# A change to a kernel

A Trainium2 kernel in raw Bass. Each change is traced through the code before it is run; then its result is given, and at the end why.

## The inputs

From the reference program:

~~~python
D_MODEL = 2048
BATCH = 1
SEQ = 256
DEPTH = 1
DEC_BATCH = 8
DEC_SEQ = 16
PAST_LEN = 256
CHUNK = 64
N_HEADS = 16
HEAD_DIM = 64
ATTN_W = N_HEADS * HEAD_DIM
POOL_WINDOWS = (2, 4, 8, 16)
POOL_GROUPS = 4
POOL_W = 1024
POOL_GW = POOL_W // POOL_GROUPS
POOL_OUT_GW = D_MODEL // POOL_GROUPS
POOL_HIST = 15
D_FF = 4 * D_MODEL
Q_BLOCK = 128
EPS = 1e-6
SCALE = HEAD_DIM ** -0.5
OFF_Q = 0
OFF_K = OFF_Q + ATTN_W
OFF_V = OFF_K + ATTN_W
OFF_F = OFF_V + ATTN_W
OFF_U = OFF_F + N_HEADS
OFF_GA = OFF_U + POOL_W
OFF_GB = OFF_GA + D_MODEL
IN_W = OFF_GB + D_MODEL
kernel_name = "fox_pool_gated_streaming_encoder"
_drawn_inputs = setup_inputs
def setup_inputs(seed: int = 0) -> dict:
    key = jax.random.key(seed)
    ks = jax.random.split(key, 24)
    f32 = jnp.float32
    nrm = lambda k, s, sc: jax.random.normal(k, s, f32) * sc
    gain = lambda k: 1.0 + 0.1 * jax.random.normal(k, (DEPTH, D_MODEL), f32)
    return {
        "x_prompt": nrm(ks[0], (BATCH, SEQ, D_MODEL), 1.0),
        "x_sample": nrm(ks[1], (DEC_BATCH, DEC_SEQ, D_MODEL), 1.0),
        "cache_k": nrm(ks[2], (DEPTH, DEC_BATCH, PAST_LEN, N_HEADS, HEAD_DIM), 1.0),
        "cache_v": nrm(ks[3], (DEPTH, DEC_BATCH, PAST_LEN, N_HEADS, HEAD_DIM), 1.0),
        "cache_logf": jax.nn.log_sigmoid(3.0 + nrm(ks[4], (DEPTH, DEC_BATCH, PAST_LEN, N_HEADS), 1.0)),
        "state_pool": nrm(ks[5], (DEPTH, DEC_BATCH, POOL_HIST, POOL_W), 1.0),
        "g_mix_pre": gain(ks[6]),
        "w_in": nrm(ks[7], (DEPTH, D_MODEL, IN_W), D_MODEL ** -0.5),
        "b_f": 3.0 + nrm(ks[8], (DEPTH, N_HEADS), 0.1),
        "w_attn_up": nrm(ks[9], (DEPTH, ATTN_W, D_MODEL), ATTN_W ** -0.5),
        "w_pool": nrm(ks[10], (DEPTH, POOL_GROUPS, POOL_GW, POOL_OUT_GW), POOL_GW ** -0.5),
        "pool_scale": gain(ks[11]),
        "w_out": nrm(ks[12], (DEPTH, D_MODEL, D_MODEL), D_MODEL ** -0.5),
        "g_mix_post": gain(ks[13]),
        "g_ffn_pre": gain(ks[14]),
        "w_ff1": nrm(ks[15], (DEPTH, D_MODEL, D_FF), D_MODEL ** -0.5),
        "w_ff2": nrm(ks[16], (DEPTH, D_FF, D_MODEL), D_FF ** -0.5),
        "g_ffn_post": gain(ks[17]),
    }
def setup_inputs(seed=0):
    import zlib
    import numpy as np
    out = dict(_drawn_inputs(seed))
    spreads = {}
    factors = {}
    for name, (base, spread) in spreads.items():
        noise = np.random.default_rng([zlib.crc32(name.encode()), seed]).standard_normal(out[name].shape)
        drawn = base * np.exp(spread * noise) if base else spread * noise
        out[name] = __import__('jax').numpy.asarray(drawn.astype(out[name].dtype))
    for name, factor in factors.items():
        out[name] = (out[name] * factor).astype(out[name].dtype)
    return out
~~~

## The kernel

This version passes the check below. Parts that the changes do not touch are left out, as marked.

~~~python
from contextlib import ExitStack
import concourse.bass as bass
from concourse import mybir
F32 = mybir.dt.float32
F32R = mybir.dt.float32r
I32 = mybir.dt.int32
ALU = mybir.AluOpType
ACT = mybir.ActivationFunctionType
P = 128
D = 2048
KD = D // P
SEQ = 256
# ... lines 13 to 15 left out
T = SEQ + BD * QS
TT = T // P
# ... lines 18 to 27 left out
DFF = 4 * D
# ... lines 29 to 33 left out
OFF_GB = OFF_GA + D
# ... lines 35 to 44 left out
U_U = 0
U_F = U_U + 8
# ... lines 47 to 50 left out
U_OUT = U_GATE + 10 * (KD // 2)
# ... lines 52 to 71 left out
Q_BANK = ({"Q1": 4, "C31": 5, "Q3": 6, "Q2": 7, "Q7": 2, "Q5": 3, "E": 0, "Q6": 1, "Q4": 4},
          {"Q1": 5, "C31": 6, "Q3": 7, "Q2": 2, "Q7": 3, "Q5": 0, "E": 1, "Q6": 4, "Q4": 5})
TOTALS = (("Q2", "Q1", "Q2", ALU.add, 0), ("Q6", "Q6", "Q1", ALU.subtract, 0), ("Q7", "Q6", "Q7", ALU.add, 2),
          ("Q1", "Q6", "Q5", ALU.add, 2), ("E", "E", "C31", ALU.subtract, 0), ("Q3", "Q1", "Q3", ALU.add, 4),
          ("Q5", "Q7", "Q5", ALU.add, 4), ("Q4", "Q4", "Q7", ALU.subtract, 3))
# ... lines 77 to 82 left out
OUT_PARTS = (((0, D // 2), (D // 2, D)), ((0, D // 2), (D // 2, D)), ((0, 768), (768, 1536), (1536, D)))
KEPT = 6
# ... lines 85 to 89 left out
def streaming_encoder(nc, x_prompt, x_sample, cache_k, cache_v, cache_logf, state_pool,
# ... lines 91 to 115 left out
    xres_dram = nc.dram_tensor("xres_dram", [TT, P, D], F32, kind="Internal").ap()
# ... lines 117 to 119 left out
    def place(name, shape, dt, offset=None):
        size = 4
        for n in shape[1:]:
            size *= n
        if offset is None:
            offset = at[0]
        at[0] = (offset + size + 31) // 32 * 32
        return nc.alloc_sbuf_tensor_at(name, shape, dt, offset=BASE + offset)
# ... lines 128 to 132 left out
    ht_hi = place("ht_hi", [P, KD, T], F32R)
    ht_lo = place("ht_lo", [P, KD, T], F32R)
    BRB = at[0]
    z_gain = place("z_gain", [P, TT, D], F32, HT)
    x_back = place("x_back", [P, TT, D], F32)
    kept_hi = place("kept_hi", [P, KEPT, UW], F32R, HT)
    kept_lo = place("kept_lo", [P, KEPT, UW], F32R)
    brb = place("brb", [P, KD, T], F32, BRB)
    xres = place("xres", [P, TT, D], F32, BRB)
    x_raw = place("x_raw", [P, XRAWS - RAWS, UW], F32, BRB)
# ... lines 143 to 149 stand in the diff
    at_hi = place("at_hi", [P, PAIRS, T], F32R)
    at_lo = place("at_lo", [P, PAIRS, T], F32R)
    END_ATT = at[0]
    ybuf = place("ybuf", [P, TT, D], F32, ATT)
    acc_a = place("acc_a", [P, 12, 512], F32, ATT)
    f_x = place("f_x", [H, T], F32, ATT)
    f_neg = place("f_neg", [H, T], F32)
    f_abs = place("f_abs", [H, T], F32)
    f_exp = place("f_exp", [H, T], F32)
    f_one = place("f_one", [H, T], F32)
# ... lines 160 to 166 left out
    gain_nat = place("gain_nat", [KD, 3, P], F32)
# ... lines 168 to 170 left out
    ident = place("ident", [P, P], F32, END_ATT)
    gains_t = place("gains_t", [P, 3, KD], F32)
# ... lines 173 to 177 left out
    ssq = place("ssq", [P, 4, TT, 4], F32)
# ... lines 179 to 193 left out
    R = (at[0] + 63) // 64 * 64
    LIMIT = nc.sbuf_usable_end - BASE
    x_sb = place("x_sb", [P, TT, D], F32, R)
# ... lines 197 to 225 left out
    mt_hi = place("mt_hi", [P, KD, T], F32R, R + 8 * KB)
    mt_lo = place("mt_lo", [P, KD, T], F32R)
    sig_b = place("sig_b", [P, KD, T], F32, R + 8 * KB)
    sig_a = place("sig_a", [P, KD, T], F32)
    junk = place("junk", [P, 512], F32)
    assert at[0] <= LIMIT
    g_post_r = place("g_post_r", [P, D], F32, R)
# ... lines 233 to 244 left out
    g_fpost_r = place("g_fpost_r", [P, D], F32)
    junk2 = place("junk2", [P, D // 2], F32, R + 24 * KB)
    junk3 = place("junk3", [P, 512], F32, R + 32 * KB)
    with ExitStack() as ctx:
        ps = ctx.enter_context(nc.psum_tensor("ps", [P, 8, 512], F32))
        def sem(name):
            return ctx.enter_context(nc.semaphore(name))
        def sems(name, n):
            return [sem(f"{name}{i}") for i in range(n)]
        G = [0, 1]
        TP = [2, 3]
        S = [4, 5, 6, 7]
        X_BANK = [4, 5, 6, 7] + [0, 1, 2, 3] * 3
        OUTER, INNER = [0, 1, 6, 7], [2, 3, 4, 5]
# ... lines 259 to 262 left out
        x_landed = sems("x_landed", TT)
        gains_landed, bf_landed = sem("gains_landed"), sem("bf_landed")
        state_landed = sem("state_landed")
        clf_landed = sem("clf_landed")
        pool_const = sem("pool_const")
        dve_const = sem("dve_const")
        sp_waited, dve_waited, pool_waited = sem("sp_waited"), sem("dve_waited"), sem("pool_waited")
        ssq_ready = sems("ssq_ready", 4)
        norm_done = sem("norm_done")
        var_ready = sems("var_ready", 4)
# ... lines 273 to 279 stand in the diff
        ht_lo_ready = sem("ht_lo_ready")
        aux_psum = sem("aux_psum")
        hist_saved, aux_saved = sem("hist_saved"), sem("aux_saved")
        f_dve = sem("f_dve")
        f_act = sem("f_act")
        fnat_psum = sem("fnat_psum")
        fnat_saved = sem("fnat_saved")
        logf_new_in = sem("logf_new_in")
        ncp_ready = sem("ncp_ready")
        ncs_ready = sem("ncs_ready")
# ... lines 290 to 385 left out
        def _(sp):
# ... lines 387 to 394 left out
            def win(k0, nk, c0, w):
                return win_v[:, k0:k0 + nk, bass.ds(c0, w)]
            sp.dma_start(gain_nat[:, 0, :], g_mix_pre.rearrange("o (k p) -> (o k) p", p=P)).then_inc(gains_landed, 16)
            for t in range(2):
                sp.dma_start(x_sb[:, t, :], xp_v[:, t, :]).then_inc(x_landed[t], 16)
            sp.dma_start(x_sb[:, 2, 0:D // 2], xs_v[:, 0:D // 2]).then_inc(x_landed[2], 16)
            sp.dma_start(x_sb[:, 2, D // 2:D], xs_v[:, D // 2:D]).then_inc(x_half_landed, 16)
# ... lines 402 to 404 left out
            pool_inputs(U_U, 512)
# ... lines 406 to 492 left out
            ready = 0
            for t in range(TT):
                for c0, c1 in OUT_PARTS[t]:
                    ready += 1
                    sp.wait_ge(out_ready, ready)
                    store_out(t, c0, c1)
            sp.wait_ge(stored, 16 * ready)
        @block.tensor
        def _(pe):
            def unit(n, more):
                pe.wait_ge(lo_ready, n + 1 + more * RAWS)
                return n % RING
            def across(n, more, bank, tiles, k0, nk, x_hi, x_lo, k_last, parts=(0, 1), banks=None):
                slot = unit(n, more)
                w = tiles * P
                if banks is None:
                    banks = [bank + c for c in range(tiles)]
                wh = w_hi[:, slot, :].rearrange("p (k w) -> p k w", w=w)
                wl = w_lo[:, slot, :].rearrange("p (k w) -> p k w", w=w)
                last = None
                for k in range(nk // 2 * parts[0], nk // 2 * (parts[-1] + 1)):
                    for c in range(tiles):
                        out = ps[:, banks[c], 0:T]
                        cols = slice(c * P, (c + 1) * P)
                        kk = k0 + k
                        pe.matmul(out, wh[:, k, cols], x_hi[:, kk, :], start=(kk == 0), stop=False)
                        pe.matmul(out, wh[:, k, cols], x_lo[:, kk, :], start=False, stop=False)
                        last = pe.matmul(out, wl[:, k, cols], x_hi[:, kk, :], start=False,
                                         stop=(kk == k_last))
                if parts[-1] == 1:
                    last.then_inc(unit_used, 1)
                return last
            def down(n, more, banks, k0, x_hi, x_lo, k_last, ended, tiles=(0, 1, 2), uses=1, kept=None):
                slot = unit(n, more)
                src_h, src_l = w_hi[:, slot, :], w_lo[:, slot, :]
                if n == C_LAST + 31:
                    src_h, src_l = end_hi[:, :], end_lo[:, :]
                elif kept is not None:
# ... lines 531 to 535 left out
                for t in tiles:
                    out = ps[:, banks[t], :]
                    rows = slice(t * P, (t + 1) * P)
                    for k in range(2):
                        kk = k0 + k
                        pe.matmul(out, x_hi[:, kk, rows], wh[:, k, :], start=(kk == 0), stop=False)
                        pe.matmul(out, x_hi[:, kk, rows], wl[:, k, :], start=False, stop=False)
                        last = pe.matmul(out, x_lo[:, kk, rows], wh[:, k, :], start=False,
                                         stop=(kk == k_last))
                    if t == TT - 1:
                        if uses:
                            last.then_inc(unit_used, uses)
                    elif k0 + 1 == k_last:
                        last.then_inc(ended, 1)
# ... lines 550 to 556 stand in the diff
                pe.transpose(ps[:, 0, 0:P], ident[:, :], ident[:, :])
            pe.wait_ge(gains_landed, 16)
            pe.transpose(ps[:, 3, 0:KD], gain_nat[:, 0, :], ident[0:KD, 0:KD]).then_inc(gain_psum, 1)
            for n in range(20):
                pe.transpose(ps[:, 0, 0:P], ident[:, :], ident[:, :])
            pe.wait_ge(gain_ready, 1)
            for t in range(TT):
# ... lines 564 to 574 stand in the diff
                        pe.wait_ge(xn_ready, TT + 1)
                    for k in (8 + 2 * q, 9 + 2 * q):
                        pe.wait_ge(ht_lo_ready, k - 3)
                        for t in range(TT):
                            turn_x(t, k)
                if q == 6:
                    pe.wait_ge(ht_lo_ready, KD)
                    pe.wait_ge(state_landed, 16)
                    for n in range(2):
                        for c in range(4):
                            last = pe.transpose(ps[:, 1 + n, c * P:c * P + BD * HIST],
                                                st_nat[:, (4 * n + c) * P:(4 * n + c + 1) * P],
                                                ident[0:BD * HIST, 0:BD * HIST])
                        last.then_inc(aux_psum, 1)
                    pe.wait_ge(clf_landed, 32)
                    for t in range(BATCH_KEYS):
                        last = pe.transpose(ps[:, 0, t * P:(t + 1) * P], clf[:, t, :], ident[:, :])
                    pe.wait_ge(gains_landed, 48)
                    for n in range(1, 3):
                        last = pe.transpose(ps[:, 0, PAST + n * KD:PAST + (n + 1) * KD], gain_nat[:, n, :],
                                            ident[0:KD, 0:KD])
                    last.then_inc(aux_psum, 1)
            for n in range(2):
                across(U_F + n, 0, 3, 1, 8 * n, 8, ht_hi, ht_lo, KD - 1)
            pe.wait_ge(u_saved, 4)
            for q in range(8):
                across(U_UB + q, 0, 4, 4, 2 * q, 2, ht_hi, ht_lo, KD - 1)
# ... lines 602 to 604 left out
            def turn_u(n):
                for c in range(4):
                    last = pe.transpose(ps[:, 6 + n, c * P:(c + 1) * P], u_new[:, 4 * n + c, :], ident[:, :])
                last.then_inc(unat_psum, 1)
            for s, g in enumerate(ORDER):
# ... lines 610 to 613 left out
                for j in range(4):
                    if s > 0:
                        pe.wait_ge([brb_act, brb_act, brb_dve, brb_dve][j], 2 * (s - 1) + 1 + j % 2)
                    for k in range(2):
                        cols = slice(j * P, (j + 1) * P)
                        kk = 2 * g + k
                        pe.matmul(ps[:, j, 0:T], wh[:, k, cols], pl_hi[:, kk, :], start=(k == 0), stop=False)
                        pe.matmul(ps[:, j, 0:T], wh[:, k, cols], pl_lo[:, kk, :], start=False, stop=False)
                        last = pe.matmul(ps[:, j, 0:T], wl[:, k, cols], pl_hi[:, kk, :], start=False,
# ... lines 623 to 626 left out
                if s == 1:
                    pe.wait_ge(u_saved, 2 * GROUPS)
                    pe.wait_ge(f_dve, 12)
                    for t in range(TT):
                        last = pe.transpose(ps[:, 7, t * H:(t + 1) * H], logf_t[:, t * P:(t + 1) * P],
                                            ident[0:H, 0:H])
                    last.then_inc(fnat_psum, 1)
                    for n in range(2):
                        for c in range(4):
                            last = pe.transpose(ps[0:QS, 4 + n, c * P:(c + 1) * P],
                                                u_p[:, 4 * n + c, HIST + SEQ - QS:HIST + SEQ], ident[:, :])
# ... lines 638 to 642 left out
            def rows_back(a, par):
                pe.wait_ge(k_saved, a + 1)
                pe.wait_ge(v_saved, a + 1)
                for x, src in ((0, kt[par]), (1, vt)):
                    if later(a):
                        pe.wait_ge(tp_free[x], a * 5)
                    for t in range(TT):
                        last = pe.transpose(ps[:, TP[x], t * P:(t + 1) * P], src[:, t * P:(t + 1) * P],
                                            ident[:, :])
# ... lines 652 to 666 left out
            def cache_keys(a, half):
                if half == 0:
                    pe.wait_ge(kc_landed, a * 16 + 16)
                for x in range(2):
                    pe.wait_ge(tp_free[x], a * 5 + 1 + half)
                    for n in range(4):
                        tile = (4 * half + 2 * x) * BATCH_KEYS + n
                        last = pe.transpose(ps[:, TP[x], n * P:(n + 1) * P], kc[:, tile, :], ident[:, :])
                    last.then_inc(tp_full[x], 1)
            def scores_sample(a, par, half):
                bank = S[2 + half]
# ... lines 678 to 685 left out
                pe.matmul(ps[:, bank, PAST:SCOL],
                          qs[par][:, 4 * half:4 * half + 4, :, :].rearrange("p b h q -> p (b h q)"),
                          kt[par][:, SEQ:T], start=True, stop=True)
                for b in range(4):
                    last = pe.matmul(ps[32 * b:32 * b + 32, bank, 0:PAST],
# ... lines 691 to 693 left out
            def turn_prompt(a):
                pe.wait_ge(prob_ready, a + 1)
                for x in range(2):
                    pe.wait_ge(tp_free[x], a * 5 + 3)
                    for n in range(3):
                        last = pe.transpose(ps[:, TP[x], n * P:(n + 1) * P], s_p[:, x, n * P:(n + 1) * P],
                                            ident[:, :])
                    last.then_inc(tp_full[x], 1)
            def turn_sample(a):
                for x in range(2):
                    pe.wait_ge(exp_ready, a * 6 + 5 + x)
                    pe.wait_ge(tp_free[x], a * 5 + 4)
                    for n in range(3):
                        last = pe.transpose(ps[:, TP[x], n * P:(n + 1) * P], s_s[:, x, n * P:(n + 1) * P],
                                            ident[:, :])
                    last.then_inc(tp_full[x], 1)
            def mix_prompt(a):
# ... lines 711 to 713 left out
                for h in range(2):
                    rows = slice(HD * h, HD * (h + 1))
# ... lines 716 to 722 left out
            def mix_sample(a):
# ... lines 724 to 727 left out
                for half in range(2):
                    cols = slice(half * P, (half + 1) * P)
                    for b in range(4):
                        for t in range(BATCH_KEYS):
                            rows = slice(32 * b, 32 * b + 32)
                            pe.matmul(ps[rows, S[1], cols],
# ... lines 734 to 736 left out
                    last = pe.matmul(ps[:, S[1], cols], pt_s[:, half, PAST:SCOL], v_nat[:, 2, :],
                                     start=False, stop=True, skip_group_check=True)
                last.then_inc(s_full[1], 1)
            def turn_out(a):
                pe.wait_ge(onat_ready, a + 1)
                pe.wait_ge(max_ready, a * 6 + 5)
                for half in range(2):
                    last = pe.transpose(ps[:, S[2], half * P:(half + 1) * P], o_nat[:, half, :], ident[:, :])
                last.then_inc(s_full[2], 1)
            def proj(n, more, hp, half, which, parts=(0, 1)):
                if half == 0 and parts[0] == 0:
# ... lines 748 to 753 left out
                bank = G[(par_of[0] + which) % 2]
                across(n, more, bank, 1, 8 * half, 8, ht_hi, ht_lo, KD - 1, parts)
# ... lines 756 to 792 left out
            def gate_a(n, more, q):
                return across(n + q, more, 0, 2, 4 * q, 4, ht_hi, ht_lo, KD - 1)
            def gate_b(n, more, jp):
                for q in range(4):
                    across(n + 4 + q, more, 2, 2, 4 * q, 4, ht_hi, ht_lo, KD - 1)
            def branch_a(n, more, jp):
                for q in range(2):
                    across(n + 8 + q, more, 4, 2, 4 * q, 4, at_hi, at_lo, PAIRS - 1)
# ... lines 801 to 832 left out
            def gate_group(n, g):
# ... lines 834 to 838 left out
                for q in range(8):
                    across(n + q, 0, 0, 4, 2 * q, 2, ht_hi, ht_lo, KD - 1, banks=mine)
# ... lines 841 to 843 left out
                for q in range(8):
                    across(n + 8 + q, 0, 0, 4, 2 * q, 2, ht_hi, ht_lo, KD - 1, banks=other)
                pe.wait_ge(ga_ready, 2 * g + 2)
                for q in range(4):
                    across(n + 16 + q, 0, 0, 4, 2 * q, 2, at_hi, at_lo, PAIRS - 1, banks=mine)
            for g in range(1, 4):
                gate_group(U_GATE + 20 * g, g)
            pe.wait_ge(gb_ready, KD // 2)
            for cg in range(3):
                if cg == 2:
                    pe.wait_ge(ssq_ready[1], 1 + TT)
                for q in range(8):
# ... lines 856 to 859 left out
                    down(U_OUT + OUT_AT[m], 0, [b, b + 1, b + 2], 2 * q, mt_hi, mt_lo, KD - 1, y_psum,
                         uses=2 if m % 4 == 3 else 1)
            def turn_h(t, g):
                for c in range(4):
                    k = 4 * g + c
                    last = pe.transpose(ps[:, TURN_BANK[t][g], c * P:(c + 1) * P], ybuf[:, t, k * P:(k + 1) * P],
                                        ident[:, :])
                last.then_inc(h2_psum, 1)
            pe.wait_ge(ssq_ready[1], 1 + 2 * TT)
            for t in range(TT):
                for q in range(8):
                    down(U_OUT + OUT_AT[24 + q], 0, [0, 1, 2], 2 * q, mt_hi, mt_lo, KD - 1, y_psum,
                         tiles=(t,), uses=2 if q == 7 else 0, kept=q if q < KEPT else None)
                    if t == TT - 1 and q < KEPT and TURN_AFTER[q] is not None:
                        if q == 1:
                            pe.wait_ge(hn_ready, 1)
                            pe.wait_ge(ssq_ready[1], 1 + 3 * TT)
# ... lines 877 to 880 left out
            for g in range(4):
                if g < 2:
                    pe.wait_ge(h2_lo_ready, g + 2)
                else:
                    pe.wait_ge(ssq_ready[1], 3 + 3 * TT)
                turn_h(1, g)
            def turn_z(t):
                pe.wait_ge(zt_ready, t + 1)
                for c in range(4):
                    last = pe.transpose(ps[:, ZT_BANK[t], c * P:(c + 1) * P], zt[:, t, c * P:(c + 1) * P],
                                        ident[:, :])
                last.then_inc(zt_psum, 1)
            def first_up():
                pe.wait_ge(h2_lo_ready, 4)
                pe.wait_ge(ssq_ready[1], 1 + 4 * TT)
                for q in range(8):
                    if q % 2 == 0:
                        pe.wait_ge(h2_lo_ready, 4 + q // 2 + 1)
                    down(U_FFN + q, 0, UP_BANK, 2 * q, ht_hi, ht_lo, KD - 1, up_psum, tiles=(0, 1))
# ... lines 900 to 904 left out
                pe.wait_ge(ssq_ready[2], 2 * TT)
                for q in range(8):
                    if q % 2 == 0:
                        pe.wait_ge(h2_lo_ready, 8 + q // 2 + 1)
                    down(U_FFN + q, 0, UP_BANK, 2 * q, ht_hi, ht_lo, KD - 1, up_psum, tiles=(2,),
# ... lines 910 to 929 left out
            def chunk(c0, lap, c):
# ... lines 931 to 934 left out
                for pr in range(4) if c0 else range(2, 4):
# ... lines 936 to 942 left out
                    for q in range(4):
                        across(cb + 4 * pr + q, more, 2 - 2 * (pr % 2), 2, 4 * q, 4,
                               ht_hi, ht_lo, KD - 1)
                    if pr == 2 and c0 == 0:
                        turn_z(2)
                if is_last:
                    for cg in range(4):
                        banks = [[4, 5, 6], [7, 0, 1]][cg % 2]
# ... lines 951 to 956 left out
                        for tiles in ((0,), (1,), (2,)) if cg == 3 else ((0, 1, 2),):
                            for q in range(4):
                                if cg == 0:
                                    pe.wait_ge(za_lo, c * 4 + (q + 1))
                                down(cb + 16 + 4 * cg + q, 0, banks, 2 * q, z_hi, z_lo,
                                     CHUNK // P - 1, o_psum, tiles)
# ... lines 963 to 994 left out
        def _(act):
            def slot(n, more):
                u = n + AHEAD
                if u >= UNITS:
                    return
                act.wait_ge(raw_landed[u % RAWS], (u // RAWS + 1) * 16 + more * 16)
                if u >= RING:
                    act.wait_ge(unit_used, u - RING + 1 + more * RAWS)
                nc.scalar.copy(w_hi[:, u % RING, :], w_raw[:, u % RAWS, :]).then_inc(hi_ready, 1)
# ... lines 1004 to 1012 stand in the diff
            def turned_hi(k):
                act.wait_ge(ht_psum, k + 1)
                nc.scalar.activation(ht_hi[:, k, :], ps[:, X_BANK[k], 0:T], ACT.Copy,
                                     scale=g_pre_t[:, k:k + 1]).then_inc(ht_hi_ready, 1)
            for t in range(TT):
                square_x(t)
            slot(-2, 0)
            act.wait_ge(gain_ready, 1)
            for k in range(4):
# ... lines 1022 to 1025 left out
            for q in range(4):
                slot(U_U + q, 0)
# ... lines 1028 to 1040 left out
            for q in range(4, 8):
                slot(U_U + q, 0)
# ... lines 1043 to 1049 left out
            act.wait_ge(unit_used, U_U + 8)
# ... lines 1051 to 1121 left out
            def out_sample(a):
                act.wait_ge(s_full[2], a * 2 + 2)
                for h in range(2):
                    rows = slice(HD * h, HD * (h + 1))
# ... lines 1126 to 1129 left out
            def queries(hp, par):
                act.wait_ge(unit_used, hp * 6 + (U_HP + 2))
                act.wait_ge(q_zero, 1)
                bank = G[par]
                for h in range(2):
                    rows = slice(HD * h, HD * (h + 1))
                    nc.scalar.mul(qp[par][rows, h, :], ps[rows, bank, 0:SEQ], SCALE)
                    last = nc.scalar.mul(qs[par][rows, :, h, :],
                                         ps[rows, bank, SEQ:T].rearrange("p (b q) -> p b q", q=QS), SCALE)
# ... lines 1139 to 1226 left out
            def sigmoid_pair(g, h, side):
                jp = 2 * g + h
                banks = (OUTER if (g % 2) ^ side else INNER)[2 * h:2 * h + 2]
                out = (sig_b if side else sig_a)[:, 2 * jp:2 * jp + 2, :]
                nc.scalar.activation(out, ps[:, banks[0]:banks[0] + 2, 0:T],
# ... lines 1232 to 1258 left out
            act.sem_inc(ssq_ready[1], 1)
# ... lines 1260 to 1273 left out
            def y_square(cg, t):
                act.wait_ge(y_saved, 3 * cg + t + 1)
                act.wait_ge(ssq_ready[1], 3 * cg + t + 1)
                nc.scalar.activation(junk[:, :], ps[:, 3 - 3 * (cg % 2) + t, :], ACT.Square,
                                     accum_out=ssq[:, 1, t, cg:cg + 1]).then_inc(ssq_ready[1], 1)
# ... lines 1279 to 1290 left out
            def x2_square(t):
                for half in range(2):
                    use = 2 * t + half
                    cols = slice(half * (D // 2), (half + 1) * (D // 2))
                    act.wait_ge(x2_ready, use + 1)
                    if use > 0:
                        act.wait_ge(ssq_ready[2], use)
                    nc.scalar.activation(ps[:, 6:8, :].rearrange("p b n -> p (b n)"), xres[:, t, cols], ACT.Square,
                                         accum_out=ssq[:, 2, t, half:half + 1]).then_inc(ssq_ready[2], 1)
            def turned_hi(t, g):
                act.wait_ge(h2_psum, t * 4 + g + 1)
                for c in range(4):
                    k = 4 * g + c
                    last = nc.scalar.activation(ht_hi[:, k, t * P:(t + 1) * P],
# ... lines 1305 to 1381 left out
            def chunk(c0, lap, c):
# ... lines 1383 to 1413 left out
                for cg in range(4):
# ... lines 1415 to 1420 left out
                    for t in range(TT):
                        use = cg * TT + t
                        act.wait_ge(o_added, c * 18 + use + 1)
                        if use > 0:
                            act.wait_ge(ssq_ready[3], use)
                        nc.scalar.activation(junk3[:, :], out_acc(t, cg), ACT.Square,
                                             accum_out=ssq[:, 3, t, cg:cg + 1]).then_inc(ssq_ready[3], 1)
# ... lines 1428 to 1435 left out
        def _(dve):
            def slot(n, more):
                u = n + AHEAD
                if u >= UNITS:
                    return
                dve.wait_ge(hi_ready, u + 1 + more * RAWS)
                nc.vector.tensor_tensor(w_lo[:, u % RING, :], w_raw[:, u % RAWS, :],
                                        f32(w_hi[:, u % RING, :]), ALU.subtract).then_inc(lo_ready, 1)
# ... lines 1444 to 1448 left out
            def norm_var(m, t0, t1, parts=1):
                total = ssq[:, m, t0:t1, 0]
                if parts > 1:
                    total = ssq_sum[:, m, t0:t1]
                    norm_step(nc.vector.tensor_reduce(total, ssq[:, m, t0:t1, 0:parts],
                                                      mybir.AxisListType.X, ALU.add))
                nc.vector.tensor_scalar(var[:, m, t0:t1], total, 1.0 / D, EPS,
                                        ALU.mult, ALU.add).then_inc(var_ready[m], 1)
            def norm_rstd(m, t0, t1, roots):
                dve.wait_ge(std_ready[m], roots)
                v, r, f = var[:, m, t0:t1], rstd[:, m, t0:t1], factor[:, m, t0:t1]
                norm_step(nc.vector.reciprocal(r, std[:, m, t0:t1]))
                if t1 - t0 == 1:
                    norm_step(nc.vector.scalar_tensor_tensor(out=f, in0=v, scalar=r, in1=r,
                                                             op0=ALU.mult, op1=ALU.mult))
                else:
                    norm_step(nc.vector.tensor_tensor(f, r, r, ALU.mult))
                    norm_step(nc.vector.tensor_tensor(f, f, v, ALU.mult))
                norm_step(nc.vector.tensor_scalar(f, f, -0.5, 1.5, ALU.mult, ALU.add))
                norm_step(nc.vector.tensor_tensor(r, r, f, ALU.mult))
            dve.wait_ge(gain_psum, 1)
            nc.vector.tensor_copy(gains_t[:, 0, :], ps[:, 3, 0:KD]).then_inc(gain_ready, 1)
            def normed_x(t, cols):
                nc.vector.tensor_scalar(x_sb[:, t, cols], x_sb[:, t, cols], rstd[:, 0, t:t + 1], None,
                                        ALU.mult).then_inc(xn_ready, 1)
            def turned_lo(k):
                dve.wait_ge(ht_hi_ready, k + 1)
# ... lines 1476 to 1499 stand in the diff
            for k in range(4, 8):
                turned_lo(k)
            for q in range(4):
                slot(U_U + q, 0)
                turned_lo(8 + 2 * q)
                turned_lo(9 + 2 * q)
            dve.wait_ge(ones_ready, 1)
            dve.sem_inc(dve_const, 1)
            dve.wait_ge(pool_const, 3)
            nc.vector.tensor_scalar(row_i[:, 1:2], row_i[:, 0:1], 5, 4, ALU.logical_shift_right,
                                    ALU.logical_shift_left).then_inc(dve_const, 1)
# ... lines 1511 to 1523 left out
            nc.vector.tensor_tensor(mask_t[:, :, :], mask_t[:, :, :], mask_new[:, :, :], ALU.add).then_inc(dve_const, 1)
            dve.wait_ge(dve_const, 10)
            nc.vector.tensor_scalar(mask_new[:, :, :], mask_t[:, :, :], MASKED, None, ALU.mult).then_inc(dve_const, 1)
# ... lines 1527 to 1533 left out
            def pool_diff(s, g):
# ... lines 1535 to 1541 left out
                for c in range(2):
                    nc.vector.scalar_tensor_tensor(
                        out=pooled[:, c, HIST:SEQ], in0=win_p[:, fin, c, 2 * HIST:HIST + SEQ], scalar=1.0 / w,
                        in1=u_p[:, 2 * g + c, 2 * HIST:HIST + SEQ], op0=ALU.mult, op1=ALU.subtract)
                    nc.vector.scalar_tensor_tensor(
                        out=pooled[:, c, SEQ:T].rearrange("p (b q) -> p b q", q=QS),
                        in0=win_s[:, fin, c, :, HIST:HIST + QS], scalar=1.0 / w,
                        in1=u_s[:, 2 * g + c, :, HIST:HIST + QS], op0=ALU.mult, op1=ALU.subtract)
                nc.vector.tensor_tensor(first[:, g, :, :], win_p[:, fin, :, HIST:2 * HIST],
                                        recip_cnt[:, g, :, :], ALU.mult).then_inc(win_step, 1)
# ... lines 1552 to 1559 left out
            for q in range(4, 8):
                slot(U_U + q, 0)
            dve.wait_ge(aux_psum, 3)
            nc.vector.tensor_copy(logf_all[:, 0:PAST], ps[:, 0, 0:PAST]).then_inc(aux_saved, 1)
            nc.vector.tensor_copy(gains_t[:, 1:3, :].rearrange("p n k -> p (n k)"),
                                  ps[:, 0, PAST + KD:PAST + 3 * KD]).then_inc(aux_saved, 1)
# ... lines 1566 to 1570 left out
            def outs(s, g):
                for j in range(2, 4):
# ... lines 1573 to 1576 left out
                    nc.vector.tensor_scalar(brb[:, 4 * g + j, :], ps[:, j, 0:T], pscale_t[:, 4 * g + j:4 * g + j + 1],
                                            None, ALU.mult).then_inc(brb_dve, 1)
# ... lines 1579 to 1582 left out
            f_step(nc.vector.tensor_scalar(f_x[:, :], ps[0:H, 3, 0:T], bf_t[:, 0:1], None, ALU.add))
            f_step(nc.vector.tensor_scalar(f_neg[:, :], f_x[:, :], 0.0, None, ALU.min))
            f_step(nc.vector.scalar_tensor_tensor(out=f_abs[:, :], in0=f_x[:, :], scalar=-1.0, in1=f_x[:, :],
                                                  op0=ALU.mult, op1=ALU.max))
# ... lines 1587 to 1589 left out
            f_step(nc.vector.tensor_scalar(f_one[:, :], f_exp[:, :], 1.0, None, ALU.add))
# ... lines 1591 to 1598 left out
            f_step(nc.vector.tensor_tensor(f_abs[:, :], f_abs[:, :], f_exp[:, :], ALU.mult))
            dve.wait_ge(f_act, 2)
            f_step(nc.vector.tensor_tensor(f_abs[:, :], f_abs[:, :], f_log[:, :], ALU.mult))
            f_step(nc.vector.scalar_tensor_tensor(out=f_log[:, :], in0=f_x[:, :], scalar=0.0, in1=f_exp[:, :],
                                                  op0=ALU.is_equal, op1=ALU.mult))
            f_step(nc.vector.tensor_tensor(f_abs[:, :], f_abs[:, :], f_log[:, :], ALU.add))
# ... lines 1605 to 1609 left out
            nc.vector.tensor_tensor_scan(ncp[:, :], ones[0:H, 0:SEQ], logf_t[:, 0:SEQ], 0.0,
                                         ALU.mult, ALU.subtract).then_inc(ncp_ready, 1)
# ... lines 1612 to 1634 left out
            nc.vector.tensor_tensor_scan(ncs[:, 0:PAST + QS], ones[:, :], logf_all[:, :], 0.0,
                                         ALU.mult, ALU.subtract).then_inc(ncs_ready, 1)
# ... lines 1637 to 1648 left out
            def biased(out, psum, bias, e):
                nc.vector.tensor_tensor_reduce(out, psum, bias, 1.0, LOWEST, ALU.add, ALU.max,
                                               mx[:, e:e + 1]).then_inc(max_ready, 1)
            def bias_prompt(a):
# ... lines 1653 to 1664 left out
                nc.vector.tensor_scalar(nmx[:, 0:4], mx[:, 0:4], -1.0, None, ALU.mult).then_inc(nmx_ready, 1)
            def bias_sample(a, half):
# ... lines 1667 to 1674 left out
                nc.vector.tensor_scalar(nmx[:, 4 + half:5 + half], mx[:, 4 + half:5 + half], -1.0, None,
                                        ALU.mult).then_inc(nmx_ready, 1)
# ... lines 1677 to 1680 left out
            def normalise_prompt(a):
# ... lines 1682 to 1684 left out
                for e in range(4):
                    c = slice(0, P) if e < 2 else slice(P, P + SEQ)
                    last = nc.vector.tensor_scalar(s_p[:, e % 2, c], s_p[:, e % 2, c], erec[:, e:e + 1], None,
                                                   ALU.mult)
# ... lines 1689 to 1702 left out
            def out_sample(a):
                dve.wait_ge(a_hi_ready, a * 2 + 2)
                for h in range(2):
                    rows = slice(HD * h, HD * (h + 1))
# ... lines 1707 to 1753 left out
            def gated_a(jp):
                dve.wait_ge(unit_used, jp * 10 + (U_GATE + 10))
                dve.wait_ge(ga_ready, jp + 1)
                nc.vector.tensor_tensor(sg_a[:, :, :], ps[:, 4:6, 0:T], sg_a[:, :, :], ALU.mult).then_inc(ta_ready, 1)
# ... lines 1758 to 1788 left out
            def group_gated(g, h):
                jp = 2 * g + h
                banks = (OUTER if g % 2 else INNER)[2 * h:2 * h + 2]
                out = sig_a[:, 2 * jp:2 * jp + 2, :]
                dve.wait_ge(ga_ready, jp + 1)
                nc.vector.tensor_tensor(out, ps[:, banks[0]:banks[0] + 2, 0:T], out, ALU.mult).then_inc(ta_ready, 1)
# ... lines 1795 to 1826 left out
            def y_out(cg, t):
                cols = slice(512 * cg, 512 * cg + 512)
# ... lines 1829 to 1832 left out
                nc.vector.tensor_tensor(ybuf[:, t, cols], ps[:, 3 - 3 * (cg % 2) + t, :], g_post_r[:, cols],
                                        ALU.mult).then_inc(y_saved, 1)
# ... lines 1835 to 1843 left out
            def x2(t):
                if t == 0:
                    dve.wait_ge(xres_landed, 48)
                for half in range(2):
                    cols = slice(half * (D // 2), (half + 1) * (D // 2))
                    nc.vector.scalar_tensor_tensor(out=xres[:, t, cols], in0=ybuf[:, t, cols],
                                                   scalar=rstd[:, 1, t:t + 1], in1=xres[:, t, cols],
                                                   op0=ALU.mult, op1=ALU.add).then_inc(x2_ready, 1)
            def var_y(t):
                dve.wait_ge(ssq_ready[1], 1 + 3 * TT + t + 1)
                norm_var(1, t, t + 1, 4)
            def var_x2(t):
                dve.wait_ge(ssq_ready[2], 2 * t + 2)
                norm_var(2, t, t + 1, 2)
            def normed(t):
                nc.vector.tensor_scalar(ybuf[:, t, :], xres[:, t, :], rstd[:, 2, t:t + 1], None,
                                        ALU.mult).then_inc(hn_ready, 1)
            def turned_lo(t, g):
                dve.wait_ge(h2_hi_ready, t * 4 + g + 1)
                for c in range(4):
                    k = 4 * g + c
                    last = nc.vector.scalar_tensor_tensor(out=ht_lo[:, k, t * P:(t + 1) * P],
                                                          in0=ps[:, TURN_BANK[t][g], c * P:(c + 1) * P],
                                                          scalar=g_fpre_t[:, k:k + 1],
                                                          in1=f32(ht_hi[:, k, t * P:(t + 1) * P]),
                                                          op0=ALU.mult, op1=ALU.subtract)
                last.then_inc(h2_lo_ready, 1)
            def square_rows(t):
                dve.wait_ge(zt_relu, t + 1)
                nc.vector.tensor_tensor(zt[:, t, :], zt[:, t, :], zt[:, t, :], ALU.mult).then_inc(zt_ready, 1)
            y_out(3, 0)
            var_y(0)
            norm_rstd(1, 0, 1, 1)
            x2(0)
            var_x2(0)
            norm_rstd(2, 0, 1, 1)
# ... lines 1880 to 1882 left out
            norm_rstd(1, 1, 2, 2)
            x2(1)
            turned_lo(0, 0)
            var_x2(1)
            norm_rstd(2, 1, 2, 2)
            normed(1)
            turned_lo(0, 1)
            turned_lo(0, 2)
            turned_lo(0, 3)
            y_out(3, 2)
            turned_lo(1, 0)
            kept_slot(U_FFN - 1)
            var_y(2)
            turned_lo(1, 1)
            norm_rstd(1, 2, 3, 3)
            kept_slot(U_FFN)
            turned_lo(1, 2)
# ... lines 1900 to 1903 left out
            turned_lo(1, 3)
            var_x2(2)
            kept_slot(U_FFN + 4)
            norm_rstd(2, 2, 3, 3)
            normed(2)
            kept_slot(U_FFN + 5)
            for g in range(4):
                turned_lo(2, g)
# ... lines 1912 to 1940 left out
            def squared(c, pr):
                dve.wait_ge(relu_ready, c * 4 + pr + 1)
                nc.vector.tensor_tensor(z_sq[:, :, :], z_sq[:, :, :], z_sq[:, :, :], ALU.mult).then_inc(sq_ready, 1)
            def row_sums(done, z, steps):
                tiles = z.rearrange("p e (t c) -> p e t c", c=P)
                dve.wait_ge(zs_lo, done)
                nc.vector.tensor_tensor(s_f[:, 0:2, :], tiles[:, 0, 0:3:2, :], tiles[:, 1, 0:3:2, :],
                                        ALU.subtract).then_inc(s_step, 1)
                nc.vector.tensor_tensor(s_f[:, 3, :], tiles[:, 0, 0, :], tiles[:, 0, 1, :], ALU.subtract)
                dve.wait_ge(s_step, steps + 1)
                nc.vector.tensor_tensor(s_f[:, 2, :], tiles[:, 0, 1, :], s_f[:, 0, :],
# ... lines 1952 to 1955 left out
            def weight_sum(c0, lap, pair, n):
# ... lines 1957 to 1967 left out
                nc.vector.tensor_tensor(dst, src, dst, ALU.add).then_inc(sum_ready, 1)
# ... lines 1969 to 1976 left out
            def evict(c0, lap, pair, q):
                bank = ps[:, Q_BANK[pair][q], :]
                dve.wait_ge(unit_used, U_FFN + CONVS * c0 + 16 + 14 * pair + CLOSED[q] + 1 + lap * (3 * CONVS))
                if c0 == 0:
                    nc.vector.tensor_copy(acc(pair, q), bank).then_inc(o_added, 1)
                else:
                    nc.vector.tensor_tensor(acc(pair, q), bank, acc(pair, q), ALU.add).then_inc(o_added, 1)
            def chunk(c0, lap, c):
# ... lines 1985 to 2017 left out
                if not is_last:
# ... lines 2019 to 2023 left out
                    for pair in range(2):
                        k0 = 16 + 14 * pair
# ... lines 2026 to 2078 left out
            def added(c, cb, cg, t):
# ... lines 2080 to 2083 left out
                bank = [[4, 5, 6], [7, 0, 1]][cg % 2][t]
                if cg == 0 and t == 0:
                    dve.wait_ge(comb, 16)
                nc.vector.tensor_tensor(out_acc(t, cg), ps[:, bank, :], out_acc(t, cg), ALU.add).then_inc(o_added, 1)
            def gained(c, cg, t):
                if cg == 0 and t == 0:
                    dve.wait_ge(gfpost_landed, 16)
                cols = slice(512 * cg, 512 * cg + 512)
                dve.wait_ge(o_added, c * 18 + 3 * cg + t + 1)
                nc.vector.tensor_tensor(z_gain[:, t, cols], out_acc(t, cg), g_fpost_r[:, cols],
                                        ALU.mult).then_inc(o_gained, 1)
            def finish(t):
                dve.wait_ge(ssq_ready[3], 3 * TT + t + 1)
# ... lines 2097 to 2100 left out
                for c0, c1 in OUT_PARTS[t]:
                    nc.vector.scalar_tensor_tensor(out=z_gain[:, t, c0:c1], in0=z_gain[:, t, c0:c1],
                                                   scalar=rstd[:, 3, t:t + 1], in1=x_back[:, t, c0:c1],
                                                   op0=ALU.mult, op1=ALU.add).then_inc(out_ready, 1)
# ... lines 2105 to 2110 left out
        def _(pool):
            nc.gpsimd.memset(ones[:, :], 1.0).then_inc(ones_ready, 1)
            nc.gpsimd.memset(ident[:, :], 0.0).then_inc(ident_zero, 1)
# ... lines 2114 to 2186 left out
            def load_bias(a):
# ... lines 2188 to 2203 left out
                nc.gpsimd.tensor_tensor(bias_s[:, :, PAST:SCOL], bias_s[:, :, PAST:SCOL], mask_new[:, :, :],
                                        ALU.add).then_inc(bias_ready, 1)
            def store_rows(a):
                cols = bass.ds(a * P, P)
                pool.wait_ge(tp_free[0], a * 5 + 1)
                pool.sem_inc(pool_waited, 1)
                pool.dma_start(kp_v[:, :, cols], k_nat[:, 0:2, :]).then_inc(k_stored, 16)
                pool.dma_start(ks_v[:, cols], k_nat[:, 2, :]).then_inc(k_stored, 16)
                pool.wait_ge(tp_free[1], a * 5 + 1)
                pool.sem_inc(pool_waited, 1)
                pool.dma_start(vp_v[:, :, cols], v_nat[:, 0:2, :]).then_inc(v_stored, 16)
                pool.dma_start(vs_v[:, cols], v_nat[:, 2, :]).then_inc(v_stored, 16)
# ... lines 2216 to 2229 left out
            with pool.Fori(0, 2) as jp:
                pool.wait_ge(gb_ready, jp + 1)
                nc.gpsimd.tensor_tensor(sg_b[:, :, :], sg_b[:, :, :], brb[:, bass.ds(jp * 2, 2), :],
                                        ALU.mult).then_inc(tb_ready, 1)
                pool.wait_ge(ta_ready, jp + 1)
                pool.wait_ge(tb_ready, jp + 1)
                nc.gpsimd.tensor_tensor(sg_a[:, :, :], sg_a[:, :, :], sg_b[:, :, :], ALU.add).then_inc(m_ready, 1)
            for g in range(1, 4):
                for jp in (2 * g, 2 * g + 1):
                    both = brb[:, 2 * jp:2 * jp + 2, :]
                    pool.wait_ge(gb_ready, jp + 1)
                    nc.gpsimd.tensor_tensor(both, sig_b[:, 2 * jp:2 * jp + 2, :], both,
                                            ALU.mult).then_inc(tb_ready, 1)
                for jp in (2 * g, 2 * g + 1):
# ... lines 2244 to 2246 left out
                    nc.gpsimd.tensor_tensor(both, sig_a[:, 2 * jp:2 * jp + 2, :], both,
                                            ALU.add).then_inc(m_ready, 1)
            pool.wait_ge(m_lo_ready, KD // 2)
            for t in range(TT):
                pool.dma_start(xres[:, t, :], xp_v[:, t, :] if t < 2 else xs_v).then_inc(xres_landed, 16)
            pool.dma_start(g_post_r[:, :], g_mix_post.broadcast_to([P, D])).then_inc(gpost_landed, 16)
# ... lines 2253 to 2255 left out
            def weight_sum(c0, lap, c, pair, n):
# ... lines 2257 to 2261 left out
                def stored(role):
                    cols = slice(512 * (2 * pair + int(role[2]) - 1), 512 * (2 * pair + int(role[2])))
# ... lines 2264 to 2280 left out
                pool.dma_start(dst, src, accum_op=ALU.add).then_inc(sum_landed[n], 16)
# ... lines 2282 to 2290 left out
            pool.dma_start(g_fpost_r[:, :], g_ffn_post.broadcast_to([P, D])).then_inc(gfpost_landed, 16)
# ... lines 2292 to 2319 left out
~~~

## The check

Each version is built for the chip and then run in the instruction-level simulator with its race detector on. The run must end, and the outputs must be finite and agree with the reference within bounds. A version can fail by a data race, a semaphore race, a deadlock, NaN or inf, wrong values, a read of memory that it has not written, or a refusal by the build. The simulator fills memory that was never written with NaN and refuses most reads of bytes that still belong to an earlier tile. The race detector takes semaphore waits and drains, with what follows from them, as order. Queue order serves between TensorE's matmuls and transposes, except in the row-tile case below; on another engine it does not order a compute instruction's write after an earlier compute instruction's read, whatever the distance. It also counts as data races, when nothing orders them, two engines on one PSUM bank and 32-partition quadrant, reads included; two matmuls from different row tiles of one tiling mode into one bank and quadrant; and two Pool instructions in which different Q7 cores both read or both write the same 16 partitions, the cores being counted from each operand's start partition. A wait on an engine's compute instruction covers its earlier compute instructions. Most reads of SBUF or PSUM bytes last written under another tensor's name are refused, padding included.

## Change 1, to the kernel above

~~~diff
--- before.py
+++ after.py
@@ -143,7 +143,6 @@
     end_hi = place("end_hi", [P, UW], F32R, BRB)
     end_lo = place("end_lo", [P, UW], F32R)
     junk0 = place("junk0", [P, D], F32, BRB)
-    junk1 = place("junk1", [P, D // 2], F32)
     u_new = place("u_new", [P, PC, BD * QS], F32, BRB + 6 * 1024)
     at[0] = BRB + 24 * 1024
     ATT = at[0]
@@ -273,7 +272,7 @@
         std_ready = sems("std_ready", 4)
         xn_ready = sem("xn_ready")
         ones_ready = sem("ones_ready")
-        x_half_landed, x_half_ssq = sem("x_half_landed"), sem("x_half_ssq")
+        x_half_landed = sem("x_half_landed")
         gain_psum, gain_ready = sem("gain_psum"), sem("gain_ready")
         ht_psum = sem("ht_psum")
         ht_hi_ready = sem("ht_hi_ready")
@@ -550,7 +549,7 @@
             def turn_x(t, k):
                 last = pe.transpose(ps[:, X_BANK[k], t * P:(t + 1) * P], x_sb[:, t, k * P:(k + 1) * P],
                                     ident[:, :])
-                if t == TT - 1:
+                if t == TT - 1 and k != 7:
                     last.then_inc(ht_psum, 1)
             pe.wait_ge(pool_const, 1)
             for n in range(10):
@@ -564,11 +563,12 @@
                 pe.wait_ge(xn_ready, t + 1)
                 for k in range(8):
                     turn_x(t, k)
-                if t < TT - 1:
-                    for n in range(16 - 8 * t):
-                        pe.transpose(ps[:, 7, 3 * P:4 * P], ident[:, :], ident[:, :])
+                bank = 7 if t < TT - 1 else X_BANK[7]
+                for n in range((16, 8, 12)[t]):
+                    last = pe.transpose(ps[:, bank, 3 * P:4 * P], ident[:, :], ident[:, :])
+            last.then_inc(ht_psum, 1)
             for q in range(8):
-                pe.wait_ge(ht_lo_ready, max(4, 2 * q + 2))
+                pe.wait_ge(ht_lo_ready, 2 * q + 2)
                 across(U_U + q, 0, 4, 4, 2 * q, 2, ht_hi, ht_lo, KD - 1)
                 if q < 4:
                     if q == 0:
@@ -1004,9 +1004,10 @@
             act.wait_ge(ones_ready, 1)
             nc.scalar.activation(root_warm[:, :], ones[:, 0:TT], ACT.Sqrt)
             def square_x(t):
-                cols = slice(0, D if t < TT - 1 else D // 2)
                 act.wait_ge(x_landed[t], 16)
-                nc.scalar.activation(junk0[:, cols], x_sb[:, t, cols], ACT.Square,
+                if t == TT - 1:
+                    act.wait_ge(x_half_landed, 16)
+                nc.scalar.activation(junk0[:, :], x_sb[:, t, :], ACT.Square,
                                      accum_out=ssq[:, 0, t, 0:1]).then_inc(ssq_ready[0], 1)
                 act.wait_ge(var_ready[0], t + 1)
                 nc.scalar.activation(std[:, 0, t:t + 1], var[:, 0, t:t + 1], ACT.Sqrt).then_inc(std_ready[0], 1)
@@ -1476,24 +1477,16 @@
                 nc.vector.scalar_tensor_tensor(out=ht_lo[:, k, :], in0=ps[:, X_BANK[k], 0:T],
                                                scalar=g_pre_t[:, k:k + 1], in1=f32(ht_hi[:, k, :]),
                                                op0=ALU.mult, op1=ALU.subtract).then_inc(ht_lo_ready, 1)
-            for t in range(TT - 1):
+            for t in range(TT):
                 dve.wait_ge(ssq_ready[0], t + 1)
                 norm_var(0, t, t + 1)
                 norm_rstd(0, t, t + 1, t + 1)
-                normed_x(t, slice(0, D))
-            dve.wait_ge(x_half_landed, 16)
-            nc.vector.tensor_tensor_reduce(junk1[:, :], x_sb[:, 2, D // 2:D], x_sb[:, 2, D // 2:D], 1.0, 0.0,
-                                           ALU.mult, ALU.add, ssq[:, 0, 2, 1:2]).then_inc(x_half_ssq, 1)
-            dve.wait_ge(x_half_ssq, 1)
-            dve.wait_ge(ssq_ready[0], TT)
-            norm_var(0, 2, 3, 2)
-            norm_rstd(0, 2, 3, 3)
-            normed_x(2, slice(0, D // 2))
-            normed_x(2, slice(D // 2, D))
+                normed_x(t, slice(0, D if t < TT - 1 else D // 2))
+            slot(-2, 0)
             dve.wait_ge(gain_ready, 1)
             for k in range(2):
                 turned_lo(k)
-            slot(-2, 0)
+            normed_x(2, slice(D // 2, D))
             for k in range(2, 4):
                 turned_lo(k)
             slot(-1, 0)
~~~

### Trace

1. Inventory of the hunks.
- Placement: `junk1` goes. `u_new` keeps its fixed offset `BRB + 6 * 1024`, and `at[0]` is reset after it.
- Semaphores: `x_half_ssq` goes; `x_half_landed` stays.
- PE `turn_x`: `ht_psum` is no longer raised for k = 7.
- PE start: fillers are now 16, 8, 12 for t = 0, 1, 2. The last twelve go to bank `X_BANK[7]`, and the final one raises `ht_psum`.
- PE loop: `max(4, 2 * q + 2)` becomes `2 * q + 2` on `ht_lo_ready`.
- ACT `square_x`: full row for every t, with a wait on `x_half_landed` for t = 2.
- DVE: one norm loop over three tiles; `slot(-2, 0)` moves before `gain_ready`; the second half of `normed_x(2, ...)` moves after `turned_lo(1)`.

2. Placement. Does any later tensor shift? `u_new` takes an explicit offset and `at[0] = BRB + 24 * 1024` follows, so nothing moves. `junk0` spans 8192 bytes from BRB and `u_new` starts at 6144, so the t = 2 square now also writes bytes of `u_new`, as t = 0 and t = 1 did. Is that write ahead of any `u_new` writer? `u_new` holds results of the U units, which need `ht_hi`. That needs transposes after `xn_ready`, which follows `ssq_ready[0]` reaching 3, so the square has completed by then. This overlap is ordered.

3. Sum of squares. `norm_var(0, t, t + 1)` has parts = 1 and reads `ssq[:, 0, t, 0]`, written by `square_x(t)` and waited by `dve.wait_ge(ssq_ready[0], t + 1)`. Element `[0, 2, 1]` is neither written nor read in the printed code now. The ACT square for t = 2 reads all 2048 columns after `x_landed[2]` ≥ 16 and `x_half_landed` ≥ 16. `x_landed[2]` covers half one and the other semaphore covers half two. DVE never waits on `x_half_landed` itself, but its `ssq_ready[0]` ≥ 3 wait follows the ACT instruction that did. The in-place scaling is ordered after both DMAs and after the ACT read. Consecutive writes of `junk0` are separated by `act.wait_ge(var_ready[0], t + 1)`, which itself needs the previous square complete.

4. Start-up deadlock question. DVE `slot(-2, 0)` waits `hi_ready` from ACT `slot(-2, 0)`, which sits after the three `square_x` calls. The last of those needs `var_ready[0]` = 3 and ends with the root. DVE gave `var_ready` before its slot, and `norm_rstd` needs only `std_ready`. No cycle. The old position of the slot was after `turned_lo(1)`; nothing in `turned_lo(0)` or `turned_lo(1)` is needed by it.

5. `xn_ready` counts. t = 0 gives 1, t = 1 gives 2, the first half of t = 2 gives 3, the second half gives 4. PE at t = 2 waits 3 and transposes k = 0..7, columns 0..1023, exactly the first half. For k ≥ 8 the printed `pe.wait_ge(xn_ready, TT + 1)` waits 4, produced after `turned_lo(1)` with no need of PE's U unit. Nothing hangs there.

6. Fillers and `ht_psum`. On t = 2, k = 0..6 raise it to 7; the twelfth filler raises it to 8. `turned_hi(7)` waits 8, and the k = 7 transpose is earlier on the same engine, where MATMULs complete in program order, so it is covered. T = 256 + 8 * 16 = 384, so filler columns 384..511 of bank 3 miss the k = 7 data. Does anyone use bank 3 meanwhile? The DVE gain copy read it, but `pe.wait_ge(gain_ready, 1)` precedes. The next reader is `turned_hi(7)`, which waits for 8. Later transposes for k ≥ 8 still raise the count one by one, because only k = 7 is excluded. Fillers of t = 0, 1 use bank 7 before any reader of it is released.

7. The shortened wait at q = 0. `across(U_U + q, 0, 4, 4, 2 * q, 2, ...)` has bank = 4 and tiles = 4, so `banks` = 4, 5, 6, 7. The first trip, k = 0, writes `ps[:, 4, 0:384]`, then 5, 6, 7, each with start=True. Which transposed data live there? `X_BANK = [4, 5, 6, 7] + ...`: k = 0 in bank 4, k = 1 in 5, k = 2 in 6, k = 3 in 7, same columns 0:384.
The old wait was max(4, 2) = 4, so all four `turned_lo` reads had completed. The new wait is 2, so only banks 4 and 5 are released. Bank 6 is still to be read by ACT `turned_hi(2)` and DVE `turned_lo(2)`; bank 7 by `turned_hi(3)` and `turned_lo(3)`.

8. Does another wait close it? `across` starts with `unit(n, more)`, a wait on `lo_ready` ≥ n + 1. The slot sequence -2, -1, then U_U + q points to U_U = 0 and AHEAD = 2 (both constants are left out), so q = 0 needs `lo_ready` ≥ 1. That is given by DVE `slot(-2, 0)`, now before `turned_lo(0)`. Even at its old place after `turned_lo(1)` it would not have covered `turned_lo(2)`. The DVE order after `turned_lo(1)` is the half-row `normed_x`, then `turned_lo(2)`, `turned_lo(3)`, then `slot(-1, 0)`. PE is released when `ht_lo_ready` = 2, before any of these. On ACT, `ht_lo_ready` = 2 implies only `ht_hi_ready` ≥ 2, so `turned_hi(2)` and `turned_hi(3)` have no order either. The `xn_ready` wait stands after the `across` call and cannot help.
So TensorE writes banks 6 and 7 with nothing ordering the writes after two engines' reads of the same bytes. The Trainium skill's PSUM page says two engines on one bank and quadrant collide, and a matmul with `first_mm` overwrites its output elements.

9. Remaining trips. At q = 1 the wait is 4, as before; q = 2 onward is unchanged. Turns of k = 8, 9 wait `ht_lo_ready` 5 and 6 before touching banks 0 and 1, which still fits. Only q = 0 is exposed. With DVE spending about a thousand elements in `normed_x` before `turned_lo(2)`, PE would probably overwrite k = 2 and 3 before DVE reads them, so `ht_lo` would be wrong too; that is a consequence of the same missing order.

10. Weighing. The norm rewrite, fillers and counts hold. The fault is the unordered PE write of banks 6 and 7 against ACT and DVE reads at q = 0. It holds on every schedule, since no wait exists, and it is met very early. Wrong values would come only downstream of it. The forecast is a data race on PSUM.

Verdict before the run: it fails with a data race (chance of passing: 3 in 100).

### Result

The version failed with a data race.

~~~text
PsumBankConflict: PSUM bank conflict (core 0): PE WRITE(ps) and the earlier Activation READ(ps) both use PSUM bank 6, partitions 0-31, and nothing orders them: the earlier instruction is Activation instruction #11 and engine PE is only synchronized with Activation instructions through #10.
Prior Instruction I-10148 : ACT Activation wait:S[ht_psum]>=3 out=[dt.float32r@ht_hi_52_set+768:[[6144, 128], [1, 384]]] in=[dt.float32@ps_set+3072:[[4096, 128], [1, 384]], 0, dt.float32@gains_t_85_set+2:[[48, 128], [1, 1]], 0] func=ActivationFunctionType.Copy  update:S[ht_hi_ready]++1
Current Instruction I-1694 :  PE Matmult out=[dt.float32@ps_set+3072:[[4096, 128], [1, 384]]] in=[dt.float32r@ht_hi_52_set:[[6144, 128], [1, 384]], dt.float32r@w_hi_50_set+256:[[3072, 128], [1, 128]]] start_tensor_calc=True stop_tensor_calc=False tile_size=(128, 128) tile_position=(0, 0) 
~~~

## Trying a fix

Steps 7 and 8 found it: the Activation read waiting for `ht_psum` >= 3 is `turned_hi(2)` (`ht_hi` offset 768 = 2 * 384), and `ps` offset 3072 is bank 6, which the q = 0 `across` overwrites. That call needs four finished `turned_lo`; only its wait supplies them for both readers.

~~~diff
--- before.py
+++ after.py
@@ -569,5 +569,5 @@
             last.then_inc(ht_psum, 1)
             for q in range(8):
-                pe.wait_ge(ht_lo_ready, 2 * q + 2)
+                pe.wait_ge(ht_lo_ready, max(4, 2 * q + 2))
                 across(U_U + q, 0, 4, 4, 2 * q, 2, ht_hi, ht_lo, KD - 1)
                 if q < 4:
~~~

Count 4 means `turned_lo(0)` to `turned_lo(3)` are done, and each waited for its `turned_hi`, so banks 4 to 7 are free of both readers. `turned_lo(3)` needs nothing from the U matmuls, so no cycle appears. The norm loop, the moved slot and half row, and the fillers all stay. The remaining risk is a second fault in those parts or in a left-out line; the counts of `xn_ready` and `ht_psum` still fit. Chance of passing: 90 in 100.

The patched version passed the check.

The run confirms that the restored count closes the race and that no second fault stops the check; the patched version was not run on a chip. The patch cures the fault. It gives up the shortened wait alone: the matmuls into banks 4 and 5, free at count 2, again wait for 4. The full-row square, the fillers and the moved DVE lines stay, but no run tested any of them alone.

## Why change 1 failed

A matmul may write a bank and quadrant only when its earlier readers on other engines are done with it, and a wait must give that order. Here one wait stands before matmuls into four banks, so its count must cover all four. The rule comes from the race detector's treatment of a shared bank and quadrant. Before the change, `max(4, 2 * q + 2)` protected these lines.

A chip is exposed too: the Trainium skill's PSUM page says two engines on one bank and quadrant at once raise `PSUM_COLLISION`. A `start=True` matmul also overwrites values not yet read.

The trace in hindsight. Steps 7 and 8 decided it, and their finding holds: the first found the unreleased banks, the second closed the escapes through `lo_ready`, ACT and `xn_ready`. Step 8 is wrong that both constants are left out: `U_U = 0` is printed, and only the value of `AHEAD` is not. Its `AHEAD` of 2 was an assumption, but the finding did not need it, since the slot in question stands before `turned_lo(2)` in any case. The DVE read of bank 6 and the reads of bank 7 were equally open, though no run reported them, and step 9's wrong `ht_lo` values were not observed. The patched version keeps the fillers, the full-row square and the moved half-row `normed_x`, which settles the doubts about them for the simulator only.

To carry over. When a wait before a multi-bank matmul group is lowered, list every bank the group's first trip writes and check that the new count, or another wait before that bank's first matmul, covers each bank's last reader on both ACT and DVE, not only the operands the group reads.
